# A change to a kernel

A Trainium2 kernel in Tile. Each change is traced through the code before it is run; then its result is given, and at the end why.

## The inputs

From the reference program:

~~~python
D_MODEL = 1024
BATCH = 1
SEQ = 256
DEPTH = 2
SSM_WIDTH = 512
SSM_GROUP = 16
SSM_GROUPS = SSM_WIDTH // SSM_GROUP
SSM_STATE = 64
LOG_DT_MIN = math.log(1e-3)
LOG_DT_MAX = math.log(1e-1)
ATTN_HEADS = 8
HEAD_DIM = 64
ATTN_WIDTH = ATTN_HEADS * HEAD_DIM
Q_BLOCK = 128
D_FF = 2816
FFN_RES = 0.5
N_SUB = 3
RMS_EPS = 1e-6
IN_WIDTH = SSM_WIDTH + 3 * ATTN_WIDTH + ATTN_HEADS + 2 * D_MODEL
kernel_name = "hybrid_s5_fox_macaron_adaln"
_drawn_inputs = setup_inputs
def setup_inputs(seed: int = 0) -> dict:
    key = jax.random.key(seed)
    ks = jax.random.split(key, 24)
    f32 = jnp.float32
    nrm = lambda k, shape, s: jax.random.normal(k, shape, f32) * s
    D, G, P, N = D_MODEL, SSM_GROUPS, SSM_STATE, SSM_GROUP
    a_im_init = jnp.pi * jnp.arange(P, dtype=f32)
    return {
        "x": nrm(ks[0], (BATCH, SEQ, D), 1.0),
        "c": nrm(ks[1], (BATCH, D), 1.0),
        "mod_w": nrm(ks[2], (DEPTH, D, N_SUB * 3 * D), 0.5 * D ** -0.5),
        "mod_b": nrm(ks[3], (DEPTH, N_SUB * 3 * D), 0.01),
        "norm_pre": 1.0 + nrm(ks[4], (DEPTH, N_SUB, D), 0.02),
        "norm_post": 1.0 + nrm(ks[5], (DEPTH, N_SUB, D), 0.02),
        "ffn_w_in": nrm(ks[6], (DEPTH, 2, D, 2 * D_FF), D ** -0.5),
        "ffn_w_out": nrm(ks[7], (DEPTH, 2, D_FF, D), D_FF ** -0.5),
        "mix_w_in": nrm(ks[8], (DEPTH, D, IN_WIDTH), D ** -0.5),
        "forget_b": 3.0 + nrm(ks[9], (DEPTH, ATTN_HEADS), 0.5),
        "ssm_a_re": -0.5 + nrm(ks[10], (DEPTH, G, P), 0.01),
        "ssm_a_im": a_im_init + nrm(ks[11], (DEPTH, G, P), 0.01),
        "ssm_log_dt": jax.random.uniform(ks[12], (DEPTH, G), f32, LOG_DT_MIN, LOG_DT_MAX),
        "ssm_b_re": nrm(ks[13], (DEPTH, G, P, N), (2 * N) ** -0.5),
        "ssm_b_im": nrm(ks[14], (DEPTH, G, P, N), (2 * N) ** -0.5),
        "ssm_c_re": nrm(ks[15], (DEPTH, G, N, P), (2 * P) ** -0.5),
        "ssm_c_im": nrm(ks[16], (DEPTH, G, N, P), (2 * P) ** -0.5),
        "ssm_d": nrm(ks[17], (DEPTH, SSM_WIDTH), 1.0),
        "glu_w": nrm(ks[18], (DEPTH, SSM_WIDTH, 2 * D), SSM_WIDTH ** -0.5),
        "attn_w_out": nrm(ks[19], (DEPTH, ATTN_WIDTH, D), ATTN_WIDTH ** -0.5),
        "mix_w_out": nrm(ks[20], (DEPTH, D, D), D ** -0.5),
    }
def setup_inputs(seed=0):
    import zlib
    import numpy as np
    out = dict(_drawn_inputs(seed))
    spreads = {}
    factors = {'mod_b': 2.841,
     'norm_pre': 4.477,
     'norm_post': 5.63,
     'ssm_a_re': 64.0,
     'ssm_a_im': 27.776,
     'ssm_log_dt': 30.368,
     'ssm_b_re': 38.92,
     'ssm_b_im': 39.496,
     'ssm_c_re': 37.52,
     'ssm_c_im': 38.72}
    for name, (base, spread) in spreads.items():
        noise = np.random.default_rng([zlib.crc32(name.encode()), seed]).standard_normal(out[name].shape)
        drawn = base * np.exp(spread * noise) if base else spread * noise
        out[name] = __import__('jax').numpy.asarray(drawn.astype(out[name].dtype))
    for name, factor in factors.items():
        out[name] = (out[name] * factor).astype(out[name].dtype)
    return out
~~~

## The kernel

This version passes the check below. Parts that the changes do not touch are left out, as marked.

~~~python
import inspect
import numpy as np
import concourse.bacc as bacc
import concourse.bass as bass
import concourse.tile as tile
from concourse import bass_utils, mybir
F32 = mybir.dt.float32
F32R = mybir.dt.float32r
I32 = mybir.dt.int32
AF = mybir.ActivationFunctionType
ALU = mybir.AluOpType
AX = mybir.AxisListType
P = 128
D = 1024
SEQ = 256
NL = 2
FF = 2816
NU = FF // 256
TAIL = 4
H = 8
DH = 64
EPS = 1e-6
ROOT = 32.0
NEG = -1e30
MAGIC = 12582912.0
RAW = 11
SLOTS = 42
AHEAD = 5
HELD = 4
DEEP = 10
SPREAD = ((0, -4), (22, -8), (4, -10))
HOLD = 1.0
KEPT = {"ffn": 10, "mix0": 8, "mix1": 24, "mix2": 24, "mix3": 16, "mix4": 11}
TABLES = (6, 11)
TICKS = (1, 2)
FIRST = 1
TURN = 0.8
SLACK = 0.3
HASTE = 0.9
ENG = {mybir.EngineType.PE, mybir.EngineType.DVE, mybir.EngineType.Activation, mybir.EngineType.SP, mybir.EngineType.Pool}
CHUNK = {"u": 0, "q": 512, "k": 1024, "v": 1536, "ga0": 2056, "ga1": 2568, "gb0": 3080, "gb1": 3592}
def sub_weights(l, s, first=False):
    if s != 1:
        f = s // 2
        fi = lambda i: [("fi", l, f, i, j) for j in range(4)]
        fo = lambda i: [("fo", l, f, 2 * i), ("fo", l, f, 2 * i + 1)]
# ... lines 47 to 67 left out
def vec(l, s, r):
    return [("mod", l, s, r, b) for b in range(8)]
def stream_order():
    order = []
    first = [("mod", 0, 0, r, k) for k in range(8) for r in (1, 0)]
    order += first[0:2] + [("fi", 0, 0, 0, 0)] + first[2:4]
    for n in range(1, 16):
        order += [("fi", 0, 0, n % 4, n // 4)] + first[3 + n:4 + n]
    mods = [
        vec(0, 0, 2) + vec(0, 1, 1) + vec(0, 1, 0),
        vec(0, 2, 1) + vec(0, 2, 0) + vec(0, 1, 2),
# ... lines 79 to 82 left out
    ]
    mods[2] += vec(1, 2, 1) + vec(1, 2, 0)
    for g in range(6):
        l, s = divmod(g, 3)
        w = sub_weights(l, s, g == 0)
        m = mods[g]
        lo, hi = SPREAD[0 if g == 0 else 1 + s % 2]
        hi += len(w)
        at = [lo + (hi - lo) * i // len(m) for i in range(len(m))]
# ... lines 92 to 100 left out
    def __init__(self, plan, name, eng):
        self.plan, self.name, self.eng = plan, name, eng
    def __getattr__(self, op):
        f = getattr(self.eng, op)
        def call(*a, **k):
            r = f(*a, **k)
            outs = [k.get("out", a[0] if a else None), k.get("accum_out")]
            aps = [x for x in (*a, *k.values()) if isinstance(x, bass.AP)]
            self.plan.issue(self.name, op, [x for x in outs if isinstance(x, bass.AP)], aps, a)
            return r
        return call
class Task:
    def __init__(self, plan, gen, rank):
        self.plan, self.gen, self.rank, self.done = plan, gen, rank, False
        plan.tasks.append(self)
        self.at = 0.0
        plan.run(self)
    def request(self):
        return self.eng, self.at
    def run(self):
        self.eng = None
        try:
            self.eng, *deps = next(self.gen)
            self.at = self.plan.ready(deps)
        except StopIteration:
            self.done, self.eng = True, None
            self.at = max(self.plan.clk[e] for e in ("dve", "act")) + self.plan.LATENCY
            self.plan.tasks.remove(self)
class Plan:
    LATENCY = 0.2
    DRAIN = 0.12
    SETS = {AF.Silu: 0, AF.Exp: 1, AF.Gelu_apprx_tanh: 2}
    def __init__(self):
        self.clk = dict.fromkeys(("pe", "dve", "act", "pool", "dma"), 0.0)
        self.times, self.tasks, self.untimed = {}, [], set()
        self.busy = False
        self.floor, self.set, self.last = None, 0, set()
    def ready(self, deps, eng=None):
        at = lambda t, e: 0.0 if e == eng else t
        return max((d if isinstance(d, float) else at(*self.times.get(d.tensor.name, (0.0, eng))) for d in deps),
                   default=0.0)
# ... lines 142 to 169 left out
        self.clk[eng] = t
        for x in outs:
            self.times[x.tensor.name] = t + (2.0 if eng == "dma" else self.LATENCY), eng
        if eng == "pe":
            self.pace()
    def run(self, task):
        busy, self.busy = self.busy, True
        task.run()
        self.busy = busy
# ... lines 179 to 194 left out
    def pace(self):
        while not self.busy:
            t = self.pick(self.clk["pe"])
            if t is None:
                return
            self.run(t)
    def advance(self, cond):
        while not cond():
            t = self.pick(1e9)
            assert t is not None
            self.run(t)
    def finish(self, task):
        while not task.done:
            if task.eng == "pe":
                self.clk["pe"] = max(self.clk["pe"], task.at)
                self.run(task)
            else:
                self.advance(lambda: task.done or task.eng == "pe")
    def tick(self, most=9):
        for t in list(self.tasks):
            eng, at = t.request()
            if eng == "pe" and at <= self.clk["pe"] + 0.2 and most:
                self.run(t)
                most -= 1
class Part:
    def __init__(self, plan, request, run, rank):
        self.request, self.run, self.get_rank = request, run, rank
        plan.tasks.append(self)
    rank = property(lambda self: self.get_rank())
class Later:
    def __init__(self, plan, vector):
        self.plan, self.vector, self.ops = plan, vector, []
    def __getattr__(self, op):
        return lambda *a, **k: self.ops.append((getattr(self.vector, op), a, k))
    def run(self):
        end = 0.0
        for f, a, k in self.ops:
            if self.plan.clk["dve"] >= end:
                yield "dve",
                end = self.plan.clk["dve"] + TURN
            f(*a, **k)
        self.ops = []
    def mix(self, a, b):
        na, nb = len(a), len(b)
        i = j = 0
        while i < na or j < nb:
            if j == nb or i < na and i * nb <= j * na:
                self.ops.append(a[i])
                i += 1
            else:
                self.ops.append(b[j])
                j += 1
    def take(self):
        ops, self.ops = self.ops, []
        return ops
class Stream:
    def __init__(self, kb, ws, order):
        self.kb, self.ws, self.order, self.plan = kb, ws, order, kb.plan
        self.dma = 0
        self.kept = KEPT["ffn"]
        self.hurry, self.over = None, []
        self.raw, self.mods, self.split = [], [], []
        self.live, self.fresh = {}, set()
        ahead = lambda: 1 if len(self.fresh) < AHEAD else 4
        Part(self.plan, self.hi_at, self.hi, ahead)
        Part(self.plan, self.lo_at, self.lo, ahead)
        Part(self.plan, self.mod_at, self.mod, self.mod_rank)
    def pump(self, most=None):
        kb, most = self.kb, most or RAW
        while self.dma < len(self.order) and len(self.raw) + len(self.mods) < most and self.used() < self.room():
            key = self.order[self.dma]
            t = kb.r4(f"raw{self.dma}")
            self.plan.floor = self.over[-DEEP] if len(self.over) >= DEEP else 0.0
            kb.nc.sync.dma_start(t, self.ws[self.dma])
            self.plan.floor = None
            (self.mods if key[0] == "mod" else self.raw).append((key, t))
            self.dma += 1
    def used(self):
        return len(self.raw) + len(self.mods) + 2 * (len(self.live) + len(self.split))
    def room(self):
        return SLOTS - self.kept - (TABLES[self.kb.stage] if self.kb.stage is not None else 0)
    def hi_at(self):
        if not self.raw or self.used() >= self.room() and len(self.fresh) + len(self.split) > 1:
            return None, 0.0
        return "act", self.plan.ready([self.raw[0][1]])
    def hi(self):
        key, t = self.raw.pop(0)
        hi = self.kb.r4("hi", F32R)
        self.kb.nc.scalar.activation(hi, t, AF.Copy)
        self.split.append((key, t, hi))
        self.pump()
    def lo_at(self):
        return ("dve", self.plan.ready([self.split[0][2]])) if self.split else (None, 0.0)
    def lo(self):
        key, t, hi = self.split.pop(0)
        lo = self.kb.r4("lo", F32R)
        self.kb.nc.vector.tensor_tensor(lo, t, hi, op=ALU.subtract)
        self.live[key] = hi, lo
        self.fresh.add(key)
        self.over.append(self.plan.clk["dve"])
    def mod_at(self):
        return ("dve", self.plan.ready([self.mods[0][1]])) if self.mods else (None, 0.0)
    def mod_rank(self):
        if self.mods and self.mods[0][0][1:3] == (0, 0) and self.mods[0][0][4] < FIRST:
            return 0
        return self.hurry if self.hurry is not None else 1 if len(self.mods) >= HELD else 3
    def mod(self):
        self.kb.mod_piece(*self.mods.pop(0))
        self.over.append(self.plan.clk["dve"])
        self.pump()
    def need(self, key):
        if key not in self.live:
            self.plan.advance(lambda: key in self.live)
        self.fresh.discard(key)
        return self.live[key]
    def done(self, key):
        del self.live[key]
        self.pump()
class Engines:
    def __init__(self, plan, nc):
        self.tensor = Timed(plan, "pe", nc.tensor)
        self.vector = Timed(plan, "dve", nc.vector)
        self.scalar = Timed(plan, "act", nc.scalar)
        self.gpsimd = Timed(plan, "pool", nc.gpsimd)
        self.sync = Timed(plan, "dma", nc.sync)
        self.raw = nc
class Kern:
    def __init__(self, tc, I, out, order):
        self.plan = Plan()
        self.tc, self.nc, self.I, self.out = tc, Engines(self.plan, tc.nc), I, out
        self.rows, self.vecs, self.xr, self.stage = {}, {0, 1}, {}, None
        self.order = order
        self.n = 0
    def r4(self, name, dtype=F32, shape=(P, D)):
        self.n += 1
        return self.r4p.tile(list(shape), dtype, tag="r4", name=f"{name}_{self.n}")
    def sm(self, name, w=16):
        self.n += 1
        return self.smp.tile([P, 16], F32, tag="sm", name=f"{name}_{self.n}")[:, 0:w]
    def psum(self, name):
        self.n += 1
        return self.psp.tile([P, D], F32, tag="ps", name=f"{name}_{self.n}")
    def task(self, gen, rank=0):
        return Task(self.plan, gen, rank)
    def finish(self, task):
        self.plan.finish(task)
    def tick(self, most=9):
        self.plan.tick(most)
    def mm3(self, out, lh, ll, rh, rl, first, last):
        mm = self.nc.tensor.matmul
        mm(out, lh, rh, start=first, stop=False)
        mm(out, lh, rl, start=False, stop=False)
        mm(out, ll, rh, start=False, stop=last)
# ... lines 348 to 365 left out
    def mod_finish(self, l, s, r, bs):
        v = self.nc.vector
        i, n = 9 * l + 3 * s + r, 3 * l + s
        at = lambda t, k: t[:, 8 * k + bs.start:8 * k + bs.stop]
        col = at(self.mc, i)
        v.tensor_tensor(col, col, at(self.mb, i), op=ALU.add)
        if r == 1:
            v.scalar_tensor_tensor(col, col, 1.0, at(self.npre, n), op0=ALU.add, op1=ALU.mult)
        elif r == 2:
            v.scalar_tensor_tensor(col, col, 1.0 if s == 1 else 0.5, at(self.npost, n), op0=ALU.mult, op1=ALU.mult)
    def mod_rows(self, i):
        nc = self.nc
        n = 8 if i == 17 else 24
        yield "pe", self.plan.clk["dve"] + 0.2
        ps = self.psum("gT")
        nc.tensor.transpose(ps[0:n, 0:P], self.mc[:, 8 * i:8 * i + n], self.ident)
        t = self.r4("gT")
        nc.vector.tensor_copy(t[0:n, 0:P], ps[0:n, 0:P])
        nc.sync.dma_start(self.scr[("g", i)], t[0:n, 0:P])
    def load_rows(self):
        i = 9 * self.l + 3 * self.s + 2
        self.st.hurry = 0
        self.plan.advance(lambda: i in self.rows)
        self.finish(self.rows[i])
        self.st.hurry = None
# ... lines 391 to 397 left out
    def sumsq(self, src, junk, name):
        ss = self.sm(name)
        self.nc.scalar.activation(junk, src, AF.Square, accum_out=ss[:, 0:1])
        return ss
    def rstd(self, ss):
        g = self.nc.gpsimd
        g.tensor_scalar(ss[:, 1:2], ss[:, 0:1], D * EPS, None, op0=ALU.add)
        g.tensor_tensor(ss[:, 2:3], ss[:, 1:2], self.mhalf, op=ALU.pow)
        return ss[:, 2:3]
# ... lines 407 to 423 left out
    def x_need(self, m, k):
        if (m, k) not in self.xr:
            self.plan.advance(lambda: (m, k) in self.xr)
        return self.xr[m, k]
    def x_parts(self, m, k):
        for i in (0, 1) if m is None else (m,):
            t = self.x_need(i, k)
            self.plan.clk["pe"] = max(self.plan.clk["pe"], t)
        i = slice(0, 2) if m is None else m
        return self.xh[:, i, k, :], self.xl[:, i, k, :]
    def x_done(self, m, k):
        self.xr[m, k] = self.plan.clk["dve"] + self.plan.LATENCY
# ... lines 436 to 447 left out
        def split():
            for k in range(8):
                yield "dve", hi[k]
                sl = slice(k * P, k * P + P)
                nc.vector.scalar_tensor_tensor(self.xl[:, m, k, :], pt[:, sl], self.mc[:, c + k:c + k + 1],
                                               self.xh[:, m, k, :], op0=ALU.add, op1=ALU.subtract)
                self.x_done(m, k)
# ... lines 455 to 475 left out
        def split():
            for b in range(2):
                s = slice(512 * b, 512 * b + 512)
                oh = self.xh[:, m, 4 * b:4 * b + 4, :].rearrange("p k t -> p (k t)")
                ol = self.xl[:, m, 4 * b:4 * b + 4, :].rearrange("p k t -> p (k t)")
                yield "act", pt
                nc.scalar.activation(oh, pt[:, s], AF.Copy, scale=0.5)
                yield "dve", self.plan.clk["act"] + self.plan.LATENCY
                nc.vector.scalar_tensor_tensor(ol, pt[:, s], 0.5, oh, op0=ALU.mult, op1=ALU.subtract)
                for k in range(4 * b, 4 * b + 4):
                    self.x_done(m, k)
        self.task(split())
    def ffn_in(self, units):
        l, f = self.l, self.s // 2
        pss = {i: self.psum(f"f{i}") for i in units}
        for j in range(4):
            for i in units:
                ps = pss[i]
                key = ("fi", l, f, i, j)
                wh, wl = self.st.need(key)
                for kk in range(2):
                    k = 2 * j + kk
                    rh, rl = self.x_parts(None, k)
                    for c in range(4):
                        w = slice(kk * 512 + c * P, kk * 512 + c * P + P)
                        self.mm3(ps[:, c * 256:c * 256 + 256], wh[:, w], wl[:, w], rh, rl,
                                 k == 0 and c % 2 == 0, k == 7 and c % 2 == 1)
                if j == 3:
                    self.ht[i] = self.task(self.ffn_act(i, pss.pop(i)))
                elif len(units) == 1 and i > 5 and j in TICKS and self.settled(i - 1):
                    self.tick(1)
                self.st.done(key)
# ... lines 508 to 520 left out
    def settled(self, i):
        t = self.ht.get(i)
        return not isinstance(t, Task) or t.done
    def unit(self, i):
        if isinstance(self.ht[i], Task):
            self.finish(self.ht[i])
        return self.ht[i]
# ... lines 528 to 548 left out
        def act():
            hm = h[:, 256 * m:256 * m + 256]
            yield "act", ps
            nc.scalar.activation(hm, o[:, 0:256], AF.Silu)
            yield "dve", h
            nc.vector.tensor_tensor(hm, hm, o[:, 256:512], op=ALU.mult)
# ... lines 555 to 565 left out
        def split():
            ht = self.r4("ht", F32R)
            src = ps.rearrange("p (m f t) -> p m f t", m=2, f=4)[:, :, 0:2, :]
            hi, lo = (ht[:, 512 * c:512 * c + 512].rearrange("p (f m t) -> p m f t", f=2, m=2) for c in range(2))
            yield "act", ps
            nc.scalar.activation(hi, src, AF.Copy)
            yield "dve", ht
            nc.vector.tensor_tensor(lo, src, hi, op=ALU.subtract)
            self.ht[i] = ht
        self.ht[i] = self.task(split())
    def out_piece(self, y, lh, ll, w, first, last):
        mm = self.nc.tensor.matmul
        wh, wl = w
        for n in range(2):
            mm(y[:, 512 * n:512 * n + 512], lh, wh[:, 512 * n:512 * n + 512], start=first, stop=False)
        for n in range(2):
            mm(y[:, 512 * n:512 * n + 512], lh, wl[:, 512 * n:512 * n + 512], start=False, stop=False)
        for n in range(2):
            mm(y[:, 512 * n:512 * n + 512], ll, wh[:, 512 * n:512 * n + 512], start=False, stop=last)
    def ffn_out(self, i, ms):
        l, f = self.l, self.s // 2
        ht = self.unit(i)
        for c in range(2):
            key = ("fo", l, f, 2 * i + c)
            w = self.st.need(key)
            if c == 1 and len(ms) == 2:
                self.tick()
            for m in ms:
                a = c * 256 + m * P
                self.out_piece(self.y[m], ht[:, a:a + P], ht[:, 512 + a:512 + a + P], w,
                               i == 0 and c == 0, i == NU - 1 and c == 1)
            if ms[-1] == 1:
                self.st.done(key)
        if ms[-1] == 1:
            del self.ht[i]
    def ffn_begin(self, hook):
        self.fps, self.ht = {}, {}
        self.ffn_nat(0, 0)
        self.ffn_nat(1, 0, hook)
    def ffn_outs(self, i):
        if i == 0:
            self.y = [self.psum("y0"), self.psum("y1")]
        self.ffn_out(i, [0, 1])
    def ffn_body(self):
# ... lines 610 to 616 left out
        for i in range(2, NU):
            self.ffn_in([i])
            if i == 2:
                self.ffn_turn(1, 1)
                if self.s == 0:
                    self.tables = self.task(self.s5_tables(1), 2)
            if i - 2 < NU - TAIL:
                self.ffn_outs(i - 2)
            if i == NU - 4:
                self.st.hurry = 1
            self.tick()
    def ffn_first(self):
        self.ht = {}
        self.ffn_in([0, 1, 2, 3])
        self.xnt = None
        self.task(self.forget_w(), 2)
        self.tables = self.task(self.s5_tables(0), 2)
        for i in range(4, NU):
            self.ffn_outs(i - 4)
            self.ffn_in([i])
            if i == NU - 5:
                self.st.hurry = 1
            self.tick()
    def ffn_tail(self, m, hook=None):
        for i in range(NU - TAIL, NU):
            self.ffn_out(i, [m])
            if hook and i > NU - TAIL:
                hook(i == NU - 1)
    def proj_nat(self, out, c, m, hook=None):
        for j in range(4):
            key = ("mi", self.l, c, j)
            wh, wl = self.st.need(key)
            for kk in range(2):
# ... lines 650 to 652 left out
                mm = self.nc.tensor.matmul
                mm(out, lh, wh[:, w], start=k == 0, stop=False)
                mm(out, lh, wl[:, w], start=False, stop=False)
                mm(out, ll, wh[:, w], start=False, stop=k == 7)
            if m == 1:
                self.st.done(key)
            if hook:
                hook(j == 3)
    def proj_both(self, ps, c):
        mm = self.nc.tensor.matmul
        for j in range(4):
            key = ("mi", self.l, c, j)
            wh, wl = self.st.need(key)
            for m in range(2):
                out = ps[:, 512 * m:512 * m + 512]
                for kk in range(2):
                    k = 2 * j + kk
                    w = slice(512 * kk, 512 * kk + 512)
                    lh, ll = self.x_parts(m, k)
                    mm(out, lh, wh[:, w], start=k == 0, stop=False)
                    mm(out, lh, wl[:, w], start=False, stop=False)
                    mm(out, ll, wh[:, w], start=False, stop=k == 7)
            self.st.done(key)
            if j < 3:
                yield False
    def proj_t(self, ps, c, hook=None):
        for j in range(4):
            key = ("mi", self.l, c, j)
            wh, wl = self.st.need(key)
            for kk in range(2):
                k = 2 * j + kk
                rh, rl = self.x_parts(None, k)
                for t in range(4):
                    w = slice(kk * 512 + t * P, kk * 512 + t * P + P)
                    self.mm3(ps[:, t * 256:t * 256 + 256], wh[:, w], wl[:, w], rh, rl, k == 0 and t % 2 == 0, k == 7 and t % 2 == 1)
            self.st.done(key)
            if hook:
                hook(j)
    def mix_vg(self, m, hook=None):
        nc = self.nc
        h = slice(512 * m, 512 * m + 512)
        for c, ps in zip(("v", "ga0"), self.pvg):
            self.proj_nat(ps[:, h], c, m, hook if c == "ga0" else None)
            if c == "v":
                nc.scalar.activation(self.v[:, h], ps[:, h], AF.Copy)
            else:
                nc.scalar.activation(self.sga[0][:, h], ps[:, h], AF.Tanh, scale=0.5)
    def mix_begin(self, hook):
        self.st.kept = KEPT["mix0"]
        self.v = self.r4("v")
        self.pvg = [self.psum(c) for c in ("v", "ga0")]
        self.sga = [self.r4("sga0")]
        self.sgb = []
        self.mix_vg(0, hook)
    def gates(self, c, tiles):
        ps = self.psum(c)
        yield from self.proj_both(ps, c)
        t = self.r4(c)
        self.nc.scalar.activation(t, ps, AF.Tanh, scale=0.5)
        tiles.append(t)
    def fill(self, cond):
        while self.fillers and not cond():
            self.fill_one()
    def fill_one(self):
        if next(self.fillers[0], True):
            self.fillers.pop(0)
    def flush(self):
        if self.begun():
            g = self.fillers[0]
            self.fill(lambda: not self.fillers or self.fillers[0] is not g)
    def begun(self):
        return self.fillers and inspect.getgeneratorstate(self.fillers[0]) == inspect.GEN_SUSPENDED
    def past(self, task):
        return lambda: task.done and task.at <= self.plan.clk["pe"] + SLACK
    def there(self, *tiles):
        return lambda: self.plan.ready(tiles) <= self.plan.clk["pe"] + SLACK
    def scratch_in(self, name, key):
        t = self.r4(name)
        self.nc.sync.dma_start(t, self.scr[key])
        return t
    def mix_body(self):
        nc, l = self.nc, self.l
        mm = nc.tensor.matmul
        tri, ones = self.tri, self.ones
        self.tables.rank = HASTE
        self.mix_vg(1)
        self.pvg = None
        self.tick()
        wf = self.consts[f"wf{l}"]
        pf = self.psum("f")
        for k in range(8):
            sl = slice(8 * k, 8 * k + 8)
            self.mm3(pf[0:8, 0:256], wf[0][:, sl], wf[1][:, sl], *self.x_parts(None, k), k == 0, k == 7)
        ft = self.r4("ft")
        nc.vector.tensor_copy(ft[0:8, 0:256], pf[0:8, 0:256])
        ps = self.psum("q")
        self.proj_t(ps, "q")
        qt = self.r4("qt")
        nc.scalar.activation(qt, ps, AF.Copy, scale=DH ** -0.5)
        self.tick()
        for m in range(2):
            nc.tensor.transpose(pf[:, 512 + 8 * m:520 + 8 * m], ft[0:8, P * m:P * m + P], self.ident[0:8, 0:8])
        lf = self.sm("lf")
        forget = self.task(self.log_sigmoid(pf[:, 512:528], lf))
# ... lines 757 to 759 left out
        nc.scalar.activation(kt, ps, AF.Copy)
        self.finish(forget)
        ps = self.psum("cum")
        mm(ps[:, 0:8], tri, lf[:, 0:8], start=True, stop=True)
        mm(ps[:, 8:16], tri, lf[:, 8:16], start=True, stop=False)
        mm(ps[:, 8:16], ones, lf[:, 0:8], start=False, stop=True)
        self.cq = self.sm("cq")
        nc.vector.tensor_copy(self.cq, ps[:, 0:16])
        self.tick()
        self.st.kept = KEPT["mix1"]
        pu = self.psum("u")
        self.proj_t(pu, "u", lambda j: j == 0 and self.forget_rows(ps))
        ps = None
        u = self.r4("U")
        spread = self.task(self.spread(pu, u))
        self.fillers = [self.gates(c, t) for c, t in (("ga1", self.sga), ("gb0", self.sgb), ("gb1", self.sgb))]
        self.mask_nb()
        sc = self.scores(0, qt, kt)
        self.at = self.r4("ath", F32R), self.r4("atl", F32R)
        while not self.tables.done and self.fillers:
            self.tick(1)
            if not self.tables.done:
                self.fill_one()
        self.finish(self.tables)
        bt = [[self.scratch_in("bt", ("bt", l, c, h)) for h in range(2)] for c in range(2)]
        dt = [self.r4("d") for h in range(2)]
        for h in range(2):
            nc.sync.dma_start(dt[h].rearrange("p (j x) -> p j x", j=8), self.scr["d"][:, 16 * l + 8 * h:16 * l + 8 * h + 8, :])
        cs = [self.scratch_in("w", ("w", l, c)) for c in range(2)]
        self.fill(self.past(sc[2]))
        self.finish(spread)
        self.probs_t(sc)
        self.fill(self.there(*dt))
        ys = self.psum("ys")
        sl = lambda j: slice(P * (j % 8), P * (j % 8) + P)
        for j in range(16):
            mm(ys[:, 64 * j:64 * j + 64], dt[j // 8][:, sl(j)], u[:, 64 * j:64 * j + 64], start=j % 8 == 0, stop=False)
        self.values(0, sc)
        sc = self.scores(1, qt, kt)
        self.flush()
        vr, vi = self.psum("vr"), self.psum("vi")
        for j in range(16):
            for c, o in ((0, vr), (1, vi)):
                mm(o[:, 64 * j:64 * j + 64], bt[c][j // 8][:, sl(j)], u[:, 64 * j:64 * j + 64], start=True, stop=True)
        bt = dt = u = None
# ... lines 805 to 809 left out
        self.st.kept = KEPT["mix2"]
        self.values(1, sc)
        yg, late = [], []
        def states(force=False):
            if late or not force and not self.past(scan)():
                return
            self.finish(scan)
            sr, si = s
            for j in range(16):
                o = ys[:, 64 * j + 1:64 * j + 64]
                mm(o, ct[0][j // 8][:, sl(j)], sr[:, 64 * j:64 * j + 63], start=False, stop=False)
                mm(o, ct[1][j // 8][:, sl(j)], si[:, 64 * j:64 * j + 63], start=False, stop=j % 8 == 7)
            ct.clear()
            s.clear()
# ... lines 824 to 839 left out
        sc = nxt = None
        while self.fillers:
            states()
            self.fill_one()
# ... lines 844 to 860 left out
        self.st.kept = KEPT["mix4"]
# ... lines 862 to 892 left out
    def forget_rows(self, ps):
        nc = self.nc
        nc.tensor.transpose(ps[0:16, 512:640], self.cq, self.ident)
        ct = self.r4("cumt")
        nc.vector.tensor_scalar(ct[0:16, 0:P], ps[0:16, 512:640], -1.0, None, op0=ALU.mult)
        row = self.scr[("nb", self.l)]
        nc.sync.dma_start(row, ct[0:16, 0:P])
        flat = row.rearrange("(m h) s -> m (h s)", m=2)
        self.nb = [self.r4(n) for n in ("nbd0", "nbp", "nbd1")]
        nc.sync.dma_start(self.nb[1], flat[0:1, :].to_broadcast([P, D]))
        nc.sync.dma_start(self.nb[2], flat[1:2, :].to_broadcast([P, D]))
    def gate_b(self, m, yb):
        for n in range(2):
            yield "dve", yb
            sb = self.sgb[n][:, 512 * m:512 * m + 512]
            self.nc.vector.scalar_tensor_tensor(sb, sb, 1.0, yb[:, 512 * n:512 * n + 512], op0=ALU.add, op1=ALU.mult)
    def merge(self, n, z):
        nc = self.nc
        for m, ps in z.items():
            yield "act", ps
            t = self.r4("tz")[:, 0:512]
            sa, sb = (g[n][:, 512 * m:512 * m + 512] for g in (self.sga, self.sgb))
            nc.scalar.activation(t, ps[:, 512:1024], AF.Tanh, scale=0.5)
            yield "dve", t
            nc.vector.scalar_tensor_tensor(t, t, 1.0, ps[:, 0:512], op0=ALU.add, op1=ALU.mult)
            nc.vector.scalar_tensor_tensor(sa, sa, 1.0, t, op0=ALU.add, op1=ALU.mult)
            nc.vector.scalar_tensor_tensor(sa, sa, 0.5, sb, op0=ALU.mult, op1=ALU.add)
# ... lines 920 to 957 left out
    def mask_nb(self):
        tt = self.nc.vector.tensor_tensor
        d0, p, d1 = (t.rearrange("p (h s) -> p h s", h=H) for t in self.nb)
        mask = self.mask[:, None, :].to_broadcast([P, H, P])
        tt(d0, p, mask, op=ALU.add)
        tt(d1, d1, mask, op=ALU.add)
# ... lines 964 to 999 left out
    def scores(self, jt, qt, kt):
        mm = self.nc.tensor.matmul
        ps = self.psum("sc")
        for h in range(2):
            s = slice(64 * h, 64 * h + 64)
            mm(ps[:, 512 * h:512 * h + 128], qt[s, 256 * jt:256 * jt + 128], kt[s, 256 * jt:256 * jt + 128],
               start=True, stop=True)
            mm(ps[:, 512 * h + 128:512 * h + 384], qt[s, 256 * jt + 128:256 * jt + 256], kt[s, 256 * jt:256 * jt + 256],
               start=True, stop=True)
        lg = self.r4("lg")
        return ps, lg, self.task(self.softmax(jt, ps, lg))
    def softmax(self, jt, ps, lg):
        nc = self.nc
        st = self.sm("st")
# ... lines 1014 to 1039 left out
    def probs_t(self, sc):
        nc = self.nc
        ps, lg, softmax = sc
        self.finish(softmax)
        for h in range(2):
            for b in range(3):
                o = slice(512 * h + 128 * b, 512 * h + 128 * b + 128)
                nc.tensor.transpose(ps[:, o], lg[:, o], self.ident)
        v2 = lambda t: t.rearrange("p (h s) -> p h s", h=2)[:, :, 0:384]
        nc.scalar.activation(v2(lg), v2(ps), AF.Copy)
# ... lines 1050 to 1066 left out
    def s5_scalars(self):
        v = Later(self.plan, self.nc.vector)
        W = 32
        T = self.r4("s5t").rearrange("p (n w) -> p n w", w=W)
        used = [0]
        def new():
            used[0] += 1
            return T[:, used[0] - 1, :]
# ... lines 1075 to 1077 left out
        A, S, M = ALU.add, ALU.subtract, ALU.mult
# ... lines 1079 to 1099 left out
        def part1():
            ts(lre, are, -1e-4, ALU.min)
            exp(dt, ldt)
        def part1e():
            tt(e, lre, dt, M)
            exp(e, e)
# ... lines 1106 to 1136 left out
        def cmul(ore, oim, a, b, t1=t1, t2=t2, t3=t3, t4=t4):
            tt(t1, a[0], b[0], M)
            tt(t2, a[1], b[1], M)
            tt(t3, a[0], b[1], M)
            tt(t4, a[1], b[0], M)
            tt(ore, t1, t2, S)
            tt(oim, t3, t4, A)
        LP, NP_, LI = self.spw[:, 0], self.spw[:, 1], self.spw[:, 2]
        def neg(o, a):
            ts(o, a, -1.0, M)
        def powers(i):
            return LP[:, i, :], LI[:, i, :]
        def part3():
            tt(LP[:, 0, :], e, cth, M)
            tt(LI[:, 0, :], e, sth, M)
            cmul(*powers(1), powers(0), powers(0))
            cmul(*powers(2), powers(1), powers(0))
            cmul(*powers(3), powers(1), powers(1))
            for i in range(4):
                neg(NP_[:, i, :], LP[:, i, :])
                neg(self.spw[:, 3, i, :], LI[:, i, :])
            r4 = self.sr4.rearrange("p l j -> p (l j)")
            tt(t1, e, e, M)
            tt(r4, t1, t1, M)
        def part4():
            unit = (cth, sth)
            for out in ((ur, ui), (self.sw4[:, 0, :], self.sw4[:, 1, :])):
                cmul(lre2, th, unit, unit, x1, x2, x3, x4)
                tt(x1, lre2, lre2, M)
                tt(x2, th, th, M)
                tt(x1, x1, x2, A)
                ts(x1, x1, -0.5, M, 1.5, A)
                tt(out[0], lre2, x1, M)
                tt(out[1], th, x1, M)
                unit = out
# ... lines 1172 to 1180 left out
            tt(t1, t1, t2, A)
            tt(t3, li, lre, M)
            tt(t4, z, aim, M)
            tt(t3, t3, t4, S)
            tt(self.sq[:, 0, :], t1, q, M)
            tt(self.sq[:, 1, :], t3, q, M)
            neg(self.sq[:, 2, :], self.sq[:, 1, :])
        def part6():
            for n, src in enumerate((LP, LI, self.spw[:, 3])):
                for i in range(3):
                    v.tensor_copy(self.srv[:, n, i, :], src[:, 2 - i, :])
        def part(*fs):
            for f in fs:
                f()
            return v.take()
        a = part(part1)
        b, c = part(part1e), part(part2)
        d, e_ = part(part3, part6, part5), part(part4)
        v.ops = a
        v.mix(b, c)
        v.mix(d, e_)
        yield from v.run()
    def s5_w(self, l):
        v = Later(self.plan, self.nc.vector)
        M, A, S = ALU.mult, ALU.add, ALU.subtract
        c, s, tm = self.r4("wc"), self.r4("ws"), self.r4("wt")
        cv, sv = (t.rearrange("p (j c) -> p j c", j=16) for t in (c, s))
        p = self.r4("pw")[:, 0:256].rearrange("p (n j) -> p n j", j=16)
        v.memset(cv[:, :, 0:1], 1.0)
        v.memset(sv[:, :, 0:1], 0.0)
        tt = lambda o, a, b, op: v.tensor_tensor(o, a, b, op=op)
        pr, pi = self.sw4[:, 0, 16 * l:16 * l + 16], self.sw4[:, 1, 16 * l:16 * l + 16]
        done = v.take()
        for i in range(6):
            n = 1 << i
            br, bi = (a[:, :, None].to_broadcast([P, 16, n]) for a in (pr, pi))
            t = tm[:, 0:16 * n].rearrange("p (j c) -> p j c", j=16)
            t2 = tm[:, 512:512 + 16 * n].rearrange("p (j c) -> p j c", j=16)
            c0, s0 = cv[:, :, 0:n], sv[:, :, 0:n]
            c1, s1 = cv[:, :, n:2 * n], sv[:, :, n:2 * n]
            tt(c1, c0, br, M)
            tt(t, s0, bi, M)
            tt(s1, c0, bi, M)
            tt(t2, s0, br, M)
            tt(c1, c1, t, S)
            tt(s1, s1, t2, A)
            large = v.take()
            if i < 5:
                a, b, x, y = (p[:, 4 * (i % 2) + d, :] for d in range(4))
                tt(x, pr, pr, M)
                tt(y, pi, pi, M)
                tt(b, pr, pi, M)
                tt(a, x, y, S)
                tt(b, b, b, A)
                tt(x, a, a, M)
                tt(y, b, b, M)
                tt(x, x, y, A)
                v.tensor_scalar(x, x, -0.5, 1.5, op0=M, op1=A)
                tt(a, a, x, M)
                tt(b, b, x, M)
                pr, pi = a, b
            small = v.take()
            v.mix(large, small)
            done += v.take()
        v.ops = done
        yield from v.run()
        self.spill(("w", l, 0), c)
        self.spill(("w", l, 1), s)
    def spill(self, key, t, cols=slice(0, D)):
        self.nc.sync.dma_start(self.scr[key][:, cols], t)
    def expand(self, dst, src, neg=0):
        for g in range(2):
            yield "act", src
            self.nc.scalar.activation(dst[:, :, :, g, :], src, AF.Copy, scale=self.half[:, 2 * neg + g:2 * neg + g + 1])
    def s5_load(self, l):
        self.bc = self.r4("bc")
        self.nc.sync.dma_start(self.bc, self.I["s5bc"][l])
    def s5_b(self, l):
        v = self.nc.vector
        M, A = ALU.mult, ALU.add
# ... lines 1261 to 1301 left out
    def s5_bt(self, l):
        nc = self.nc
        for c in range(2):
            for h in range(2):
                yield "pe", self.bd[c][h]
                ps = self.psum("bT")
                for j in range(8):
                    s = slice(P * j, P * j + P)
                    nc.tensor.transpose(ps[:, s], self.bd[c][h][:, s], self.ident)
                t = self.r4("bT")
                nc.scalar.activation(t, ps, AF.Copy)
                self.spill(("bt", l, c, h), t)
    def s5_c(self, l):
        v3 = lambda c: self.bc[:, 512 + 256 * c:768 + 256 * c].rearrange("p (j n) -> p j n", j=16)
        self.cp = [self.r4(n).rearrange("p (j s n) -> p j s n", j=16, s=4) for n in ("cpr", "cpi")]
        yield from self.powers(self.cp, 0, 4, (v3(0), v3(1)), [self.spw[:, n, :, 16 * l:16 * l + 16] for n in (0, 3, 3, 1)],
                    self.r4("ct"))
    def s5_cq(self, l, qd):
        self.cd = []
        for c in range(2):
            d = self.r4("cd")[:, 0:640].rearrange("p (j s g n) -> p j s g n", j=4, s=5, g=2)
            src = self.bc[:, 512 + 256 * c:768 + 256 * c].rearrange("p (j s n) -> p j s n", j=16, s=1)
            js = slice(4 * qd, 4 * qd + 4)
            yield from self.expand(d[:, :, 0:1], src[:, js], neg=c)
            yield from self.expand(d[:, :, 1:5], self.cp[c][:, js])
            self.cd.append(d)
        for c, d in enumerate(self.cd):
            o = self.scr[("c", l, c, qd // 2)].rearrange("p (j x) -> p j x", j=8)[:, 4 * (qd % 2):4 * (qd % 2) + 4, :]
            self.nc.sync.dma_start(o, d[:, :, 1:5].rearrange("p j s g n -> p j (s g n)"))
    def s5_d(self, l, qd, kt):
        nc = self.nc
        mm = nc.tensor.matmul
        yield "pe", *self.cd
        ps = self.psum("D")
        for j in range(4):
            jj = 4 * qd + j
            for c in range(2):
                lhs = self.bd[c][jj // 8][:, P * (jj % 8) + 96:P * (jj % 8) + 128]
                mm(ps[32 * j:32 * j + 32, 0:P], lhs, self.cd[c][:, j, 0:4].rearrange("p s g n -> p (s g n)"),
                   start=c == 0, stop=c == 1)
        k = kt[:, P * qd:P * qd + P]
        nc.scalar.activation(k, ps[:, 0:P], AF.Copy)
        yield "dve", kt
        nc.vector.scalar_tensor_tensor(k[:, 0:32], self.consts["i32"], self.consts["dsk"][:, 4 * l + qd:4 * l + qd + 1],
                                       k[:, 0:32], op0=ALU.mult, op1=ALU.add)
    def s5_place(self, l, kt):
        k = kt.rearrange("p (q x) -> p q x", q=4)
        d = self.scr["d"][:, 16 * l:16 * l + 16, :].rearrange("p (q j) x -> p q j x", q=4)
        for s in range(4):
            for j in range(4):
                self.nc.sync.dma_start(d[32 * s:32 * s + 32, :, j, 32 * s:], k[32 * j:32 * j + 32, :, 0:P - 32 * s])
    def s5_tables(self, l):
        if l == 0:
            z = self.r4("zero")
            self.nc.gpsimd.memset(z[:, 0:96], 0.0)
            for s in range(1, 4):
                self.nc.sync.dma_start(self.scr["d"][32 * s:32 * s + 32, :, 0:32 * s],
                                       z[32 * s:32 * s + 32, None, 0:32 * s].to_broadcast([32, 32, 32 * s]))
            yield from self.s5_scalars()
        self.stage = 0
        self.s5_load(l)
        yield from self.s5_w(l)
        self.stage = 1
        yield from self.s5_b(l)
        yield from self.s5_bt(l)
        yield from self.s5_c(l)
        kt = self.r4("kt")[:, 0:512]
        for q in range(4):
            yield from self.s5_cq(l, q)
            yield from self.s5_d(l, q, kt)
        self.s5_place(l, kt)
        self.stage = None
        self.bd = self.cd = self.cp = self.bc = None
    def run(self):
        tc, nc, I = self.tc, self.nc, self.I
        pool = tc.tile_pool
        with (tc.manual_schedule(engines=ENG), pool(name="cst", bufs=1) as cst, pool(name="r4p", bufs=SLOTS) as self.r4p,
              pool(name="smp", bufs=16) as self.smp,
              pool(name="psp", bufs=4, space=bass.MemoryType.PSUM) as self.psp):
            self.x = [cst.tile([P, D], F32, name=f"x{m}") for m in range(2)]
            self.xh = cst.tile([P, 2, 8, P], F32R, name="xh")
            self.xl = cst.tile([P, 2, 8, P], F32R, name="xl")
            self.crow = cst.tile([P, D], F32, name="crow")
            self.ident = cst.tile([P, P], F32, name="ident")
            cols = cst.tile([P, 244], F32, name="cols")
            small = cst.tile([P, 56], F32, name="small")
            cm = cst.tile([P, 3, P], F32, name="cm")
            self.s5p = cst.tile([P, 3, 32], F32, name="s5p")
            self.spw = cst.tile([P, 4, 4, 32], F32, name="spw")
            self.srv = cst.tile([P, 3, 3, 32], F32, name="srv")
            self.sq = cst.tile([P, 3, 32], F32, name="sq")
            self.sw4 = cst.tile([P, 2, 32], F32, name="sw4")
            self.sr4 = cst.tile([P, 2, 16], F32, name="sr4")
            self.mc = cst.tile([P, 144], F32, name="mc")
            self.plan.untimed = {t.tensor.name for t in (self.xh, self.xl, self.mc)}
            self.mhalf = cst.tile([P, 1], F32, name="mhalf")
            wfh = cst.tile([P, 2, 64], F32R, name="wfh")
            wfl = cst.tile([P, 2, 64], F32R, name="wfl")
            crow, one = self.r4("c0"), self.r4("one")
            nc.sync.dma_start(crow[0:1, :], I["c"])
            nc.sync.dma_start(self.x[0], I["x"][0])
            nc.sync.dma_start(self.ident, I["cm"][:, 3, :])
            nc.sync.dma_start(self.x[1], I["x"][1])
            self.st = Stream(self, I["ws"], self.order)
            self.st.pump(2)
            nc.sync.dma_start(cols, I["cols"])
            self.st.pump()
            self.mb, self.npre, self.npost = cols[:, 0:144], cols[:, 144:192], cols[:, 192:240]
            self.half = cols[:, 240:244]
            self.consts = {"dsk": small[:, 0:8], "fb": small[:, 8:24], "i32": small[:, 24:56]}
            self.tri, self.ones, self.mask = (cm[:, i, :] for i in range(3))
            nc.gpsimd.memset(self.mhalf, -0.5)
            self.scr = {"d": tc.dram_tile([P, 32, P], F32, name="sd")}
            for l in range(2):
                for h in range(2):
                    for c in range(2):
                        self.scr[("bt", l, c, h)] = tc.dram_tile([P, D], F32, name=f"sbt{l}{c}{h}")
                        self.scr[("c", l, c, h)] = tc.dram_tile([P, D], F32, name=f"sc{l}{c}{h}")
                    self.scr[("w", l, h)] = tc.dram_tile([P, D], F32, name=f"sw{l}{h}")
                self.scr[("nb", l)] = tc.dram_tile([16, P], F32, name=f"snb{l}")
                for r in range(3):
                    i = 9 * l + 3 * r + 2
# ... lines 1424 to 1436 left out
            pt = [self.psum("xnt").rearrange("p (k m t) -> p k m t", k=4, m=2) for _ in range(2)]
            for m in range(2):
                r = self.rstd(ss[m])
                nc.vector.tensor_scalar(xn[m], self.x[m], r, None, op0=ALU.mult)
                for k in range(8):
                    nc.tensor.transpose(pt[k // 4][:, k % 4, m, :], xn[m][:, k * P:k * P + P], self.ident)
            self.xnt = [self.r4("xnt").rearrange("p (k m t) -> p k m t", k=4, m=2) for _ in range(2)]
            def keep(h, src):
                yield "act", src
                nc.scalar.activation(self.xnt[h], src, AF.Copy)
            for h in range(2):
                self.task(keep(h, pt[h]), h)
            nc.gpsimd.tensor_scalar(cols[:, 144:240], cols[:, 144:240], ROOT, None, op0=ALU.mult)
            ss = ps = pt = xn = crow = one = None
            self.plan.busy = False
            nc.sync.dma_start(self.s5p, I["s5p"])
            nc.sync.dma_start(small, I["small"])
            nc.sync.dma_start(cm, I["cm"][:, 0:3, :])
            def forget_w():
                wf = self.r4("wf")[:, 0:128].rearrange("p (l n) -> p l n", l=2)
                nc.sync.dma_start(wf, I["wf"])
                yield "act", wf
                nc.scalar.activation(wfh, wf, AF.Copy)
                yield "dve", wfh
                nc.vector.tensor_tensor(wfl, wf, wfh, op=ALU.subtract)
            self.forget_w = forget_w
            for l in range(2):
                self.consts[f"wf{l}"] = wfh[:, l, :], wfl[:, l, :]
            xn = [None, None]
            for g in range(6):
                self.l, self.s = l, s = divmod(g, 3)
                nxt = divmod(g + 1, 3) if g < 5 else None
                begin, body, tail = ((self.ffn_begin, self.ffn_body if g else self.ffn_first, self.ffn_tail) if s != 1 else
                                     (self.mix_begin, self.mix_body, self.mix_tail))
                if g:
                    begin(self.hook(chain, lambda: self.pre_split(1, xn[1], l, s)))
                body()
                if s == 0 and l == 1:
                    self.finish(self.tables)
                rows = self.load_rows()
                self.st.kept = KEPT["ffn"]
                tail(0)
# ... lines 1479 to 1482 left out
                self.y = rows = None
            self.finish(chain)
    def hook(self, task, go):
        state = [False]
        def call(last):
            if state[0]:
                return
            if not last and not (task.done and task.at <= self.plan.clk["pe"]):
                return
            self.finish(task)
            go()
            state[0] = True
        return call
# ... lines 1496 to 1519 left out
def layout(a, order):
# ... lines 1521 to 1531 left out
    small[:, 24:56] = np.tile(np.eye(32), (4, 1))
# ... lines 1533 to 1536 left out
    s5p = np.stack([gp(a["ssm_a_re"]), gp(a["ssm_a_im"]), gp(ldt)], axis=1)
    wf = a["mix_w_in"][:, :, 2048:2056].reshape(NL, 8, P, 8).transpose(2, 0, 1, 3).reshape(P, NL, 64)
# ... lines 1539 to 1546 left out
def kernel(**inputs):
    a = {k: np.asarray(v) for k, v in inputs.items()}
    order = stream_order()
    ins = layout(a, order)
    nc = bacc.Bacc("TRN2", target_bir_lowering=False, num_devices=1)
    I = {k: nc.dram_tensor(k, list(v.shape), F32, kind="ExternalInput").ap() for k, v in ins.items()}
    out = nc.dram_tensor("out", [2, P, D], F32, kind="ExternalOutput")
# ... lines 1554 to 1560 left out
~~~

## The check

Each version is built for the chip and then run in the instruction-level simulator with its race detector on. The run must end, and the outputs must be finite and agree with the reference within bounds. A version can fail by a data race, a semaphore race, a deadlock, NaN or inf, wrong values, a read of memory that it has not written, or a refusal by the build. The simulator fills memory that was never written with NaN and refuses most reads of bytes that still belong to an earlier tile. Tile gives a tile its slot at its first write; tiles of one tag take their slots in the order in which the code first writes them, while other ready work may be reordered; a deadlock over slots is found when the kernel is built.

## Change 1, to the kernel above

~~~diff
--- before.py
+++ after.py
@@ -28,7 +28,7 @@
 AHEAD = 5
 HELD = 4
 DEEP = 10
-SPREAD = ((0, -4), (22, -8), (4, -10))
+SPREAD = ((0, -4), (16, -10), (4, -10))
 HOLD = 1.0
 KEPT = {"ffn": 10, "mix0": 8, "mix1": 24, "mix2": 24, "mix3": 16, "mix4": 11}
 TABLES = (6, 11)
@@ -252,7 +252,7 @@
         self.kb, self.ws, self.order, self.plan = kb, ws, order, kb.plan
         self.dma = 0
         self.kept = KEPT["ffn"]
-        self.hurry, self.over = None, []
+        self.hurry, self.over, self.held = None, [], False
         self.raw, self.mods, self.split = [], [], []
         self.live, self.fresh = {}, set()
         ahead = lambda: 1 if len(self.fresh) < AHEAD else 4
@@ -261,7 +261,7 @@
         Part(self.plan, self.mod_at, self.mod, self.mod_rank)
     def pump(self, most=None):
         kb, most = self.kb, most or RAW
-        while self.dma < len(self.order) and len(self.raw) + len(self.mods) < most and self.used() < self.room():
+        while not self.held and self.dma < len(self.order) and len(self.raw) + len(self.mods) < most and self.used() < self.room():
             key = self.order[self.dma]
             t = kb.r4(f"raw{self.dma}")
             self.plan.floor = self.over[-DEEP] if len(self.over) >= DEEP else 0.0
@@ -629,7 +629,7 @@
         self.ht = {}
         self.ffn_in([0, 1, 2, 3])
         self.xnt = None
-        self.task(self.forget_w(), 2)
+        self.wf = self.task(self.forget_w(), 2)
         self.tables = self.task(self.s5_tables(0), 2)
         for i in range(4, NU):
             self.ffn_outs(i - 4)
@@ -738,6 +738,7 @@
         self.mix_vg(1)
         self.pvg = None
         self.tick()
+        self.finish(self.wf)
         wf = self.consts[f"wf{l}"]
         pf = self.psum("f")
         for k in range(8):
@@ -786,6 +787,7 @@
         for h in range(2):
             nc.sync.dma_start(dt[h].rearrange("p (j x) -> p j x", j=8), self.scr["d"][:, 16 * l + 8 * h:16 * l + 8 * h + 8, :])
         cs = [self.scratch_in("w", ("w", l, c)) for c in range(2)]
+        self.st.held = False
         self.fill(self.past(sc[2]))
         self.finish(spread)
         self.probs_t(sc)
@@ -1193,6 +1195,7 @@
             for f in fs:
                 f()
             return v.take()
+        yield "dve", self.s5p
         a = part(part1)
         b, c = part(part1e), part(part2)
         d, e_ = part(part3, part6, part5), part(part4)
@@ -1357,7 +1360,8 @@
             for s in range(1, 4):
                 self.nc.sync.dma_start(self.scr["d"][32 * s:32 * s + 32, :, 0:32 * s],
                                        z[32 * s:32 * s + 32, None, 0:32 * s].to_broadcast([32, 32, 32 * s]))
-            yield from self.s5_scalars()
+            while not self.scalars.done:
+                yield "dve", self.plan.clk["dve"] + 1.0
         self.stage = 0
         self.s5_load(l)
         yield from self.s5_w(l)
@@ -1370,6 +1374,7 @@
             yield from self.s5_cq(l, q)
             yield from self.s5_d(l, q, kt)
         self.s5_place(l, kt)
+        self.st.held = self.s == 1
         self.stage = None
         self.bd = self.cd = self.cp = self.bc = None
     def run(self):
@@ -1405,6 +1410,7 @@
             self.st = Stream(self, I["ws"], self.order)
             self.st.pump(2)
             nc.sync.dma_start(cols, I["cols"])
+            nc.sync.dma_start(self.s5p, I["s5p"])
             self.st.pump()
             self.mb, self.npre, self.npost = cols[:, 0:144], cols[:, 144:192], cols[:, 192:240]
             self.half = cols[:, 240:244]
@@ -1449,7 +1455,6 @@
             nc.gpsimd.tensor_scalar(cols[:, 144:240], cols[:, 144:240], ROOT, None, op0=ALU.mult)
             ss = ps = pt = xn = crow = one = None
             self.plan.busy = False
-            nc.sync.dma_start(self.s5p, I["s5p"])
             nc.sync.dma_start(small, I["small"])
             nc.sync.dma_start(cm, I["cm"][:, 0:3, :])
             def forget_w():
@@ -1460,6 +1465,7 @@
                 yield "dve", wfh
                 nc.vector.tensor_tensor(wfl, wf, wfh, op=ALU.subtract)
             self.forget_w = forget_w
+            self.scalars = self.task(self.s5_scalars(), 2)
             for l in range(2):
                 self.consts[f"wf{l}"] = wfh[:, l, :], wfl[:, l, :]
             xn = [None, None]
~~~

### Trace

1. The hunks, in order.
- `SPREAD[1]` goes from (22, -8) to (16, -10): positions of "mod" pieces in the weight stream.
- `Stream.held` is added, initially False; `pump` issues no "r4" raw loads while it is True.
- `self.wf` keeps the `forget_w` task; `mix_body` finishes it before reading `wfh`/`wfl`.
- `mix_body` clears `held` after the `bt`, `dt`, `cs` loads.
- `s5_scalars` gains `yield "dve", self.s5p`.
- `s5_tables(0)` polls `self.scalars.done` instead of running `s5_scalars` inline.
- `s5_tables` ends with `held = self.s == 1`.
- The `s5p` DMA moves up, between `pump(2)` and `pump()`.
- `s5_scalars` becomes its own rank-2 task, created in `run` before the `g` loop. It touches tile "s5t" (tag r4), `s5p`, `spw`, `srv`, `sq`, `sw4`, `sr4`.
No semaphore is written by hand and no PSUM tile is added.

2. SPREAD. The index is `0 if g == 0 else 1 + s % 2`, so entry 1 serves g = 2, 3, 5 (s = 2, 0, 2). With W = `len(w)`, `at` runs from 16 towards W − 10, where it ran from 22 towards W − 8. An FFN has 11 units of four "fi" and two "fo" keys, about 66: the range becomes 16..56, increasing and inside the list. Do mod vectors arrive later than needed? They come earlier at both ends. `layout` and `Kern` receive the same `order`, so `ws[self.dma]` still matches `order[self.dma]`. The tail of `stream_order` and `mod_piece` are left out.

3. `self.finish(self.wf)`. `ffn_first` sets `self.wf` at g = 0; `mix_body` first runs at g = 1, so the name exists. At g = 4 the task is done and `while not task.done` exits at once. The line guarantees that the writes `activation(wfh, wf, ...)` and `tensor_tensor(wfl, ...)` are traced before the `mm3` that reads them. Its requests are "act" and "dve", both reachable through `advance`.

4. The `s5p` load. It is a plain HBM to SBUF copy on the sync queue into a `cst` tile, 3 × 32 fp32 per partition, no cast. It now precedes the creation of `self.scalars` in trace order, so every read in `s5_scalars` comes after the write and Tile draws the dependency. Nothing here relies on queue order.

5. Starting `s5_scalars` early. `Task.__init__` calls `plan.run(self)`, which executes the generator up to the first yield: `T = self.r4("s5t")`, the `new()` views, then `yield "dve", self.s5p`. `self.plan.busy = False` was set earlier; `run` sets and restores it. `ready` uses `d.tensor.name`, as `plan.untimed` does for other `cst` tiles, and falls back to a default when a name is absent. The later `part(...)` calls only record into `Later`; `v.run()` emits them in order.

What does it read before others write? Printed parts read views of `T`, `s5p`-derived values, `spw` and `sq`. `part6` reads `spw` after `part3` inside list `d`, whose order `mix` keeps. `small` and `cm` are loaded just above the task creation, and `mhalf` and `cols` earlier still. All operations go to `self.nc.vector`, so no activation table is involved in the printed lines. `exp`, `part2` and `part5` are partly left out.

6. Slot order of "s5t". The tile is named before the loop and first written when the task is picked; it gets its slot at that write. It is one 4 KiB slot out of `SLOTS = 42`, now live during `ffn_in([0, 1, 2, 3])`. Is it counted? `room()` is 42 − 10 = 32 while `stage` is None. In the old code `s5_scalars` also ran with `stage` None, because `self.stage = 0` follows it. The new neighbours are the two `xnt` tiles and up to four `ffn_act` results: 2 + 4 + 1 = 7, plus activation temporaries in left-out lines, against 10 kept. The old position had "zero", "wf" and the four units as neighbours. The margin cannot be summed fully; the printed count stays under 10. SBUF size is unchanged, since `bufs` is unchanged.

7. The polling loop. `while not self.scalars.done: yield "dve", clk + 1.0` emits no instruction. Can it starve the scalars task? Each poll asks for a time 1.0 after the DVE clock, while `Later.run` yields `"dve",` with no dependencies, so `ready` gives 0.0. With equal ranks the scalars task is always ready sooner. At g = 1 `self.tables.rank = HASTE` (0.9) lifts the poller above rank 2. If the scalars were unfinished then, the choice would rest on `pick`, which is left out. The scalars task starts before all of `ffn_first`: eleven units of matmuls, each matmul calling `pace`. Its work is some hundred small [128, 32] operations, so it is done far earlier. `done` is set only after the last operation is traced, so `s5_w` reads `sw4` after `part4` wrote it. `s5_tables(1)` skips the loop and reads the same tiles at columns 16..31.

8. `held`, layer 0. `self.s` is read when the tables task ends. If it ends during g = 0, `held` is False. If it ends during g = 1, `held` is True until the clearing line. Can a `need` starve in between? Case one: it ends inside the `while not self.tables.done and self.fillers` loop through `self.tick(1)`; then `if not self.tables.done` skips `fill_one`, and the path to `held = False` contains only scratch loads. Case two: it ends inside `self.finish(self.tables)`; same path. Case three: it ends earlier in `mix_body`, or inside a `fill_one`, via `pace` or `advance`. Then only keys already in `raw`, `split` or `live` are available. A filler step needs one key before it yields, so the loop case survives. An end before the q, k or u projections could exhaust the buffer and trip `assert t is not None`. The last "pe" request (`s5_d`, q = 3) runs from `tick` or `finish` in the printed lines. The loop written around `tables.done`, and the `HASTE` rank, indicate that the tables end late, though simulated times cannot be computed by hand.

9. After clearing. `held = False` does not call `pump`. The next `hi`, `mod` or `done` does. If `raw`, `mods`, `split` and `live` were all empty the next `need` would assert; the hold is short and earlier pumping keeps the buffer near `room()`, so a `done` follows.

10. `held`, layer 1. The tables start at g = 3 and `if s == 0 and l == 1: self.finish(self.tables)` ends them with `self.s == 0`, so `held` stays False.

11. Weighing. No new operand, PSUM use or unordered access appears. The possible faults, none certain: a trace-time assertion from `held` starving the stream (step 8), then a slot deadlock from the shifted schedule (step 6). The riskiest new access is `s5_w` reading `sw4` from a separate task, closed by `while not self.scalars.done`. The forecast is a pass.

Verdict before the run: it passes the check (chance of passing: 77 in 100).

### Result

The version passed the check.

## Why change 1 passed

A near version read memory that it had not written, or went out of bounds:

~~~text
RuntimeError: Attempt to read data for sbuf tensor wfl_87 (id: 24) accessed memory that's uninitialized
~~~

From that version to this one:

~~~diff
--- before.py
+++ after.py
@@ -630,5 +630,5 @@
         self.ffn_in([0, 1, 2, 3])
         self.xnt = None
-        self.task(self.forget_w(), 2)
+        self.wf = self.task(self.forget_w(), 2)
         self.tables = self.task(self.s5_tables(0), 2)
         for i in range(4, NU):
@@ -739,4 +739,5 @@
         self.pvg = None
         self.tick()
+        self.finish(self.wf)
         wf = self.consts[f"wf{l}"]
         pf = self.psum("f")
~~~

The weakest place is the read of `wfl` in `mix_body`. The rule comes from the code and from how Tile tracks dependencies: a read is ordered only behind writes traced before it. `forget_w` is a generator, so `tensor_tensor(wfl, wf, wfh, op=ALU.subtract)` is traced only when the plan resumes it after `yield "dve", wfh`.

The near version's message names `wfl_87`. In `mm3` the first two matmuls read `lh` (`wfh`) and the third reads `ll` (`wfl`). The ScalarE copy had therefore likely been traced while the VectorE step was still pending. That matmul read `wfl` with no write before it; on the chip it would read stale SBUF (not run).

`self.wf = self.task(self.forget_w(), 2)` keeps the handle. `self.finish(self.wf)` then loops `while not task.done` before the eight `mm3` calls, so both writes precede the read whatever the plan picks.

The original kernel has the near version's lines and passes. No printed line protected it, only the plan's timing, which reached the rank-2 step early enough. The change shifted that timing. Competing VectorE requests likely kept winning, such as those of `Later.run`, ready at 0.0, or the tables at `HASTE` 0.9. `pick` is left out, so this is not confirmed.

The trace in hindsight. Step 3 decided it: the finish puts both writes before `mm3`. Step 11 still named `sw4` as the riskiest access, while the near run points to `wfl`.

Step 8 is false in "it ends ... through `self.tick(1)`". `tick` resumes only "pe" requests, with `busy` set, and the last one stops at `yield "dve", kt`. The task ends on a "dve" resume, through `pace` or `advance`.

Step 7's "done far earlier" and step 9's "so a `done` follows" were guesses; steps 2, 5 and 6 rested partly on left-out lines. The pass settles both ranked doubts for this build: no assertion from `held`, no slot deadlock.

To carry over. When a change moves or adds tasks in a trace-time scheduler of generators, check every tile written inside a deferred task for a line that forces the task to finish before the first read is traced. Where the read stands in other code and nothing else places it behind the write, a version that passed without such a line, or one that waits until the write is traced as `x_need` does, relied on timing alone.
